# A change to a kernel

A Trainium2 kernel in Tile. Each change is traced through the code before it is run; then its result is given, and at the end why.

## The inputs

From the reference program:

~~~python
D_MODEL = 1024
BATCH = 1
SEQ = 2048
DEPTH = 1
CONV_CH = 512
CONV_WIDTH = 31
N_HEADS = 8
N_KV_HEADS = 2
HEAD_DIM = 64
WINDOW = 128
ATTN_BLOCK = 128
N_GROUPS = 4
EXPERTS_PER_GROUP = 8
N_EXPERTS = N_GROUPS * EXPERTS_PER_GROUP
EXPERT_TOP_K = 2
D_FF_EXPERT = 512
MOE_BLOCK = 128
NORM_EPS = 1e-6
Q_DIM = N_HEADS * HEAD_DIM
KV_DIM = N_KV_HEADS * HEAD_DIM
IN_COLS = 2 * CONV_CH + Q_DIM + 2 * KV_DIM + 2 * D_MODEL
kernel_name = "hybrid_conv_swa_sink_alibi_hiermoe"
_drawn_inputs = setup_inputs
def setup_inputs(seed: int = 0) -> dict:
    key = jax.random.key(seed)
    ks = jax.random.split(key, 24)
    f32 = jnp.float32
    def nrm(k, shape, scale):
        return jax.random.normal(k, shape, f32) * scale
    L = DEPTH
    return {
        "x": jax.random.normal(ks[0], (BATCH, SEQ, D_MODEL), f32),
        "g_mix": 1.0 + nrm(ks[1], (L, D_MODEL), 0.02),
        "w_in": nrm(ks[2], (L, D_MODEL, IN_COLS), D_MODEL ** -0.5),
        "w_dw": nrm(ks[3], (L, CONV_WIDTH, 1, CONV_CH), CONV_WIDTH ** -0.5),
        "b_dw": nrm(ks[4], (L, CONV_CH), 0.02),
        "ln_conv_g": 1.0 + nrm(ks[5], (L, CONV_CH), 0.02),
        "ln_conv_b": nrm(ks[6], (L, CONV_CH), 0.02),
        "sinks": nrm(ks[7], (L, N_HEADS), 0.5),
        "w_conv_out": nrm(ks[8], (L, CONV_CH, D_MODEL), CONV_CH ** -0.5),
        "w_attn_out": nrm(ks[9], (L, Q_DIM, D_MODEL), Q_DIM ** -0.5),
        "w_out": nrm(ks[10], (L, D_MODEL, D_MODEL), D_MODEL ** -0.5),
        "g_ffn": 1.0 + nrm(ks[11], (L, D_MODEL), 0.02),
        "w_group": nrm(ks[12], (L, D_MODEL, N_GROUPS), D_MODEL ** -0.5),
        "b_group": nrm(ks[13], (L, N_GROUPS), 0.01),
        "w_expert": nrm(ks[14], (L, D_MODEL, N_EXPERTS), D_MODEL ** -0.5),
        "b_expert": nrm(ks[15], (L, N_EXPERTS), 0.01),
        "w_gate": nrm(ks[16], (L, N_EXPERTS, D_MODEL, D_FF_EXPERT), D_MODEL ** -0.5),
        "w_up": nrm(ks[17], (L, N_EXPERTS, D_MODEL, D_FF_EXPERT), D_MODEL ** -0.5),
        "w_down": nrm(ks[18], (L, N_EXPERTS, D_FF_EXPERT, D_MODEL), D_FF_EXPERT ** -0.5),
        "g_final": 1.0 + nrm(ks[19], (D_MODEL,), 0.02),
    }
def setup_inputs(seed=0):
    import zlib
    import numpy as np
    out = dict(_drawn_inputs(seed))
    spreads = {}
    factors = {'g_mix': 3.146,
     'ln_conv_g': 10.199,
     'ln_conv_b': 11.262,
     'sinks': 37.742,
     'b_group': 24.378,
     'b_expert': 18.337,
     'g_final': 8.059,
     'b_dw': 6.489,
     'g_ffn': 4.526}
    for name, (base, spread) in spreads.items():
        noise = np.random.default_rng([zlib.crc32(name.encode()), seed]).standard_normal(out[name].shape)
        drawn = base * np.exp(spread * noise) if base else spread * noise
        out[name] = __import__('jax').numpy.asarray(drawn.astype(out[name].dtype))
    for name, factor in factors.items():
        out[name] = (out[name] * factor).astype(out[name].dtype)
    return out
~~~

## The kernel

This version passes the check below.

~~~python
from contextlib import ExitStack
import concourse.bass as bass
import concourse.tile as tile
from concourse import mybir
from concourse._compat import with_exitstack
from concourse.masks import make_identity
F32 = mybir.dt.float32
F32R = mybir.dt.float32r
BF16 = mybir.dt.bfloat16
I32 = mybir.dt.int32
AF = mybir.ActivationFunctionType
OP = mybir.AluOpType
AX = mybir.AxisListType
ENG = mybir.EngineType
PSUM = bass.MemoryType.PSUM
T, D = 2048, 1024
CC, CW = 512, 31
NH, HD, WIN = 8, 64, 128
NG, EG, NE = 4, 8, 32
FF = 512
EPS = 1e-6
TC = 512
NCH = T // TC
NT = TC // 128
RAW, WBUF, AHEAD = 5, 17, 5
FIXED = 2
NBMAX = T // 128
KD = D // 128
BIG = 1.0e30
def _f(ap):
    return ap.bitcast(F32)
def rsqrt(nc, pool, x, shape, scale, tag):
    V = nc.vector
    v = pool.tile(shape, F32, name=tag + "v")
    V.tensor_scalar(v, x, scale, EPS, op0=OP.mult, op1=OP.add)
    r = pool.tile(shape, F32, name=tag + "r")
    nc.scalar.activation(r, v, AF.Sqrt)
    V.reciprocal(r, r)
    V.tensor_tensor(v, v, r, OP.mult)
    V.tensor_tensor(v, v, r, OP.mult)
    V.tensor_scalar(v, v, -0.5, 1.5, op0=OP.mult, op1=OP.add)
    V.tensor_tensor(r, r, v, OP.mult)
    return r
class Dense:
    def __init__(self, tc, ctx, con, a, d):
        self.tc, self.nc, self.con, self.a, self.d = tc, tc.nc, con, a, d
        ec = ctx.enter_context
        self.xn = ec(tc.tile_pool(name="xn", bufs=1))
        self.gm = ec(tc.tile_pool(name="gm", bufs=24))
        self.raw = ec(tc.tile_pool(name="draw", bufs=3))
        self.whi = ec(tc.tile_pool(name="dwhi", bufs=3))
        self.wlo = ec(tc.tile_pool(name="dwlo", bufs=3))
        self.wk = ec(tc.tile_pool(name="dwk", bufs=1))
        self.sm = ec(tc.tile_pool(name="dsm", bufs=2))
        self.ps = ec(tc.tile_pool(name="dps", bufs=1, space=PSUM))
        wk = self.wk
        self.hist = wk.tile([128, 4, CW - 1], F32, name="hist")
        self.nc.vector.memset(self.hist, 0.0)
        self.khi, self.klo, self.vhi, self.vlo = [
            wk.tile([128, 128 + TC], F32R, name=n) for n in ("khi", "klo", "vhi", "vlo")]
        self.xhi, self.xlo = [self.xn.tile([128, KD, TC], F32R, name=n) for n in ("xhi", "xlo")]
        self.qhi, self.qlo = [wk.tile([128, 4, TC], F32R, name=n) for n in ("qhi", "qlo")]
    def unit(self, dt=F32):
        return self.gm.tile([128, CW - 1 + TC], dt, name="gm")
    def scratch(self):
        return self.wk.tile([128, TC], F32, name="sg", bufs=3)
    def mm(self):
        return self.ps.tile([128, 512], F32, name="mm", bufs=4)
    def tp(self):
        return self.ps.tile([128, 512], F32, name="tp", bufs=2)
    def split(self, hi, lo, src):
        self.nc.scalar.copy(hi, src)
        self.nc.vector.tensor_sub(lo, src, _f(hi))
    def weights(self, parts):
        raw = self.raw.tile([128, 1024], F32, name="raw")
        for dst, src in parts:
            self.nc.sync.dma_start(dst(raw), src)
        hi = self.whi.tile([128, 1024], F32R, name="whi")
        lo = self.wlo.tile([128, 1024], F32R, name="wlo")
        self.split(hi, lo, raw)
        return hi, lo
    def wcols(self, w, c0):
        src = w.rearrange("(k p) c -> p k c", p=128)[:, :, c0:c0 + 128]
        return self.weights([(lambda r: r.rearrange("p (k c) -> p k c", c=128), src)])
    def prod3(self, out, ws, xs):
        n = len(ws)
        for k in range(n):
            (wh, wl), (xh, xl) = ws[k], xs[k]
            for i, (w, x) in enumerate(((wh, xh), (wh, xl), (wl, xh))):
                self.nc.tensor.matmul(out, w, x, start=k == 0 and i == 0, stop=k == n - 1 and i == 2)
    def rstd(self, ss, n, cnt):
        return rsqrt(self.nc, self.sm, ss, [128, n], 1.0 / cnt, "rs")
    def norm_in(self, c):
        nc, con = self.nc, self.con
        for i in range(NT):
            x = self.wk.tile([128, D], F32, name="x", bufs=2)
            nc.sync.dma_start(x, self.a.x[c * TC + i * 128:c * TC + (i + 1) * 128, :])
            sq = self.scratch().bitcast(BF16)
            ss = self.sm.tile([128, 1], F32, name="ss")
            nc.scalar.activation(sq, x, AF.Square, accum_out=ss)
            rs = self.rstd(ss, 1, D)
            nc.vector.scalar_tensor_tensor(x, x, rs, con.gmix, op0=OP.mult, op1=OP.mult)
            for s in range(2):
                p = self.tp()
                for k in range(4):
                    nc.tensor.transpose(p[:, k * 128:(k + 1) * 128], x[:, (4 * s + k) * 128:(4 * s + k + 1) * 128],
                                        con.ident)
                dst = (slice(None), slice(4 * s, 4 * s + 4), slice(i * 128, (i + 1) * 128))
                self.split(self.xhi[dst], self.xlo[dst], p.rearrange("p (k t) -> p k t", t=128))
        self.xT = [(self.xhi[:, k, :], self.xlo[:, k, :]) for k in range(KD)]
    def proj(self, c0=None, w=None):
        if w is None:
            w = self.wcols(self.a.w_in, c0)
        hi, lo = w
        p = self.mm()
        self.prod3(p, [(hi[:, k * 128:(k + 1) * 128], lo[:, k * 128:(k + 1) * 128]) for k in range(KD)], self.xT)
        return p
    def conv_in(self, c, t):
        nc = self.nc
        pg = self.proj(CC + t * 128)
        sg = self.scratch()
        nc.scalar.activation(sg, pg, AF.Sigmoid)
        self.behind(self.CONV_STEP)
        pa = self.proj(t * 128)
        v = self.unit()
        nc.gpsimd.tensor_copy(v[:, 0:CW - 1], self.hist[:, t, :])
        nc.vector.tensor_mul(v[:, CW - 1:], pa, sg)
        nc.gpsimd.tensor_copy(self.hist[:, t, :], v[:, TC:])
        self.behind(self.CONV_STEP)
        if t == 0:
            self.acc = []
        self.bg.append(self.conv(t, v))
    CONV_STEP = 5
    def behind(self, n):
        while n and self.bg:
            try:
                next(self.bg[0])
                n -= 1
            except StopIteration:
                self.bg.pop(0)
    def qkv(self, c):
        nc, con = self.nc, self.con
        win = self.a.w_in.rearrange("(k p) c -> p k c", p=128)
        q0 = 2 * CC
        if c:
            for t in (self.khi, self.klo, self.vhi, self.vlo):
                nc.scalar.copy(t[:, 0:128], _f(t[:, TC:]))
        p = self.proj(q0 + 512)
        self.split(self.khi[:, 128:], self.klo[:, 128:], p)
        self.behind(self.CONV_STEP)
        p = self.proj(q0 + 640)
        vc = self.scratch()
        nc.scalar.copy(vc, p)
        pv = self.tp()
        for i in range(NT):
            nc.tensor.transpose(pv[:, i * 128:(i + 1) * 128], vc[:, i * 128:(i + 1) * 128], con.ident)
        self.split(self.vhi[:, 128:], self.vlo[:, 128:], pv)
        self.behind(self.CONV_STEP)
        for j in range(4):
            parts = []
            for s in range(2):
                cs = q0 + (j + 4 * s) * HD
                parts.append((lambda r, s=s: r.rearrange("p (k c) -> p k c", c=128)[:, :, s * HD:(s + 1) * HD],
                              win[:, :, cs:cs + HD]))
            p = self.proj(w=self.weights(parts))
            nc.scalar.activation(self.qhi[:, j, :], p, AF.Copy, scale=HD ** -0.5)
            nc.vector.scalar_tensor_tensor(self.qlo[:, j, :], p, HD ** -0.5, _f(self.qhi[:, j, :]),
                                           op0=OP.mult, op1=OP.subtract)
            self.behind(self.CONV_STEP)
    def conv(self, t, v):
        nc, con = self.nc, self.con
        a = self.unit()[:, :TC]
        self.acc.append(a)
        nc.vector.tensor_scalar(a, v[:, 0:TC], con.cw[:, t, 0:1], con.cw[:, t, CW:CW + 1], op0=OP.mult, op1=OP.add)
        yield
        for j in range(1, CW):
            nc.vector.scalar_tensor_tensor(a, v[:, j:j + TC], con.cw[:, t, j:j + 1], a, op0=OP.mult, op1=OP.add)
            yield
    def conv_norm(self, c):
        nc, con = self.nc, self.con
        pm = self.mm()
        for t in range(4):
            nc.tensor.matmul(pm, con.mean, self.acc[t], start=t == 0, stop=t == 3)
        for t in range(4):
            nc.vector.tensor_sub(self.acc[t], self.acc[t], pm)
        pv = self.mm()
        for t in range(4):
            sq = self.scratch()
            nc.scalar.activation(sq, self.acc[t], AF.Square)
            nc.tensor.matmul(pv, con.mean, sq, start=t == 0, stop=t == 3)
        rs, t2 = self.scratch(), self.scratch()
        nc.scalar.activation(rs, pv, AF.Sqrt, bias=con.eps)
        nc.vector.reciprocal(rs, rs)
        nc.scalar.activation(t2, rs, AF.Square)
        nc.vector.scalar_tensor_tensor(t2, pv, EPS, t2, op0=OP.add, op1=OP.mult)
        nc.vector.tensor_scalar(t2, t2, -0.5, 1.5, op0=OP.mult, op1=OP.add)
        nc.vector.tensor_mul(rs, rs, t2)
        self.y = []
        for t in range(4):
            a = self.acc[t]
            nc.vector.tensor_mul(a, a, rs)
            nc.scalar.activation(a, a, AF.Silu, bias=con.cw[:, t, CW + 2:CW + 3], scale=con.cw[:, t, CW + 1:CW + 2])
            hi, lo = self.unit(F32R)[:, :TC], self.unit(F32R)[:, :TC]
            self.split(hi, lo, a)
            self.y.append((hi, lo))
    def gate(self, j):
        g = []
        for s in range(2):
            p = self.proj(2 * CC + 768 + s * D + j * 128)
            t = self.unit()[:, :TC]
            self.nc.scalar.activation(t, p, AF.Sigmoid)
            g.append(t)
            self.behind(self.CONV_STEP)
        self.gates.append(g)
    def attend(self, c, n, kv):
        nc, con, wk, sm = self.nc, self.con, self.wk, self.sm
        first = c == 0 and n == 0
        k0 = 128 if first else 0
        ps_ = slice(64 * kv, 64 * kv + 64)
        qs = slice(n * 128, n * 128 + 128)
        ks = slice(n * 128 + k0, n * 128 + 256)
        S = wk.tile([128, 4, 256], F32, name="h", bufs=NT)
        sink = con.sinks[:, kv * 4:kv * 4 + 4]
        m = sm.tile([128, 4], F32, name="m")
        for pair in range(2):
            p = self.ps.tile([128, 2, 256], F32, name="sc", bufs=2)
            for hh in range(2):
                j = pair * 2 + hh
                ops = ((self.qhi, self.khi), (self.qhi, self.klo), (self.qlo, self.khi))
                for i, (q, k) in enumerate(ops):
                    nc.tensor.matmul(p[:, hh, k0:], q[ps_, j, qs], k[ps_, ks], start=i == 0, stop=i == 2)
            for hh in range(2):
                j = pair * 2 + hh
                nc.vector.tensor_tensor_reduce(S[:, j, k0:], p[:, hh, k0:], con.bias[:, kv * 4 + j, k0:], 1.0,
                                               sink[:, j:j + 1], OP.add, OP.max, m[:, j:j + 1])
        nm = sm.tile([128, 4], F32, name="nm")
        nc.vector.tensor_scalar(nm, m, -1.0, None, op0=OP.mult)
        den = sm.tile([128, 4], F32, name="den")
        for j in range(4):
            nc.scalar.activation(S[:, j, k0:], S[:, j, k0:], AF.Exp, bias=nm[:, j:j + 1], accum_out=den[:, j:j + 1])
        es = sm.tile([128, 4], F32, name="es")
        nc.vector.tensor_tensor(es, sink, nm, OP.add)
        nc.scalar.activation(es, es, AF.Exp)
        nc.vector.tensor_tensor(den, den, es, OP.add)
        rd = sm.tile([128, 4], F32, name="rd")
        nc.vector.reciprocal(rd, den)
        for j in range(4):
            nc.vector.tensor_scalar(S[:, j, k0:], S[:, j, k0:], rd[:, j:j + 1], None, op0=OP.mult)
        PT = {}
        for kb in range(1 if first else 0, 2):
            p = self.tp()
            for j in range(4):
                nc.tensor.transpose(p[:, j * 128:(j + 1) * 128], S[:, j, kb * 128:(kb + 1) * 128], con.ident)
            hi = wk.tile([128, 512], F32R, name="phi", bufs=2)
            lo = wk.tile([128, 512], F32R, name="plo", bufs=2)
            self.split(hi, lo, p)
            PT[kb] = (hi, lo)
        o = self.mm()
        kbs = sorted(PT)
        self.prod3(o, [(self.vhi[:, (n + kb) * 128:(n + kb + 1) * 128], self.vlo[:, (n + kb) * 128:(n + kb + 1) * 128])
                       for kb in kbs], [PT[kb] for kb in kbs])
        src = o[ps_, :].rearrange("p (j q) -> p j q", q=128)
        self.split(self.qhi[ps_, :, qs], self.qlo[ps_, :, qs], src)
    def merge_attn(self, c):
        nc = self.nc
        wao = self.a.w_attn_out.rearrange("(s j p) c -> s p j c", s=2, p=HD)
        for j in range(0, KD, 2):
            cs = slice(j * 128, (j + 2) * 128)
            r3 = lambda r: r.rearrange("p (k c) -> p k c", c=256)
            hi, lo = self.weights([(lambda r: r3(r)[0:64], wao[0, :, :, cs]), (lambda r: r3(r)[64:128], wao[1, :, :, cs])])
            for s in range(2):
                p = self.mm()
                self.prod3(p, self.wtiles(hi, lo, s), [(self.qhi[:, k, :], self.qlo[:, k, :]) for k in range(4)])
                ga = self.gates[j + s][1]
                nc.vector.tensor_mul(ga, ga, p)
    @staticmethod
    def wtiles(hi, lo, s):
        return [(hi[:, k * 256 + s * 128:k * 256 + (s + 1) * 128], lo[:, k * 256 + s * 128:k * 256 + (s + 1) * 128])
                for k in range(4)]
    def merge_conv(self, c):
        nc = self.nc
        wco = self.a.w_conv_out.rearrange("(k p) c -> p k c", p=128)
        self.mg = []
        for j in range(0, KD, 2):
            cs = slice(j * 128, (j + 2) * 128)
            hi, lo = self.weights([(lambda r: r.rearrange("p (k c) -> p k c", c=256), wco[:, :, cs])])
            for s in range(2):
                p = self.mm()
                self.prod3(p, self.wtiles(hi, lo, s), self.y)
                gc, ga = self.gates[j + s]
                nc.vector.tensor_mul(p, gc, p)
                nc.vector.tensor_add(p, ga, p)
                mh, ml = self.unit(F32R)[:, :TC], self.unit(F32R)[:, :TC]
                self.split(mh, ml, p)
                self.mg.append((mh, ml))
    def out_proj(self, c):
        nc, con, wk = self.nc, self.con, self.wk
        hs = []
        for i in range(NT):
            h = wk.tile([128, D], F32, name="h", bufs=NT)
            nc.sync.dma_start(h, self.a.x[c * TC + i * 128:c * TC + (i + 1) * 128, :])
            hs.append(h)
        wo = self.a.w_out.rearrange("(k p) c -> p k c", p=128)
        for q in range(4):
            cs = slice(q * 256, (q + 1) * 256)
            ws = []
            for s in range(2):
                hi, lo = self.weights([(lambda r: r.rearrange("p (k c) -> p k c", c=256), wo[:, 4 * s:4 * s + 4, cs])])
                ws += [(hi[:, k * 256:(k + 1) * 256], lo[:, k * 256:(k + 1) * 256]) for k in range(4)]
            for i in range(NT):
                p = self.mm()
                ts = slice(i * 128, (i + 1) * 128)
                self.prod3(p[:, :256], [(mh[:, ts], ml[:, ts]) for mh, ml in self.mg], ws)
                nc.vector.tensor_add(hs[i][:, cs], hs[i][:, cs], p[:, :256])
        ss = self.sm.tile([128, NT], F32, name="ss")
        for i in range(NT):
            rows = slice(c * TC + i * 128, c * TC + (i + 1) * 128)
            nc.sync.dma_start(self.d.h[rows, :], hs[i])
            sq = self.scratch().bitcast(BF16)
            nc.scalar.activation(sq, hs[i], AF.Square, accum_out=ss[:, i:i + 1])
        rs = self.rstd(ss, NT, D)
        for i in range(NT):
            rows = slice(c * TC + i * 128, c * TC + (i + 1) * 128)
            nc.vector.scalar_tensor_tensor(hs[i], hs[i], rs[:, i:i + 1], con.gffn, op0=OP.mult, op1=OP.mult)
            nc.sync.dma_start(self.d.xn2[rows, :], hs[i])
        self.hs = hs
    def router(self, c):
        nc, con, wk, sm = self.nc, self.con, self.wk, self.sm
        pl = self.mm()
        for k in range(KD):
            p = self.tp()
            for i in range(NT):
                nc.tensor.transpose(p[:, i * 128:(i + 1) * 128], self.hs[i][:, k * 128:(k + 1) * 128], con.ident)
            hi = wk.tile([128, 512], F32R, name="phi", bufs=2)
            lo = wk.tile([128, 512], F32R, name="plo", bufs=2)
            self.split(hi, lo, p)
            nc.tensor.matmul(pl, con.wr[:, k, :], hi, start=k == 0, stop=False)
            nc.tensor.matmul(pl, con.wr[:, k, :], lo, start=False, stop=k == KD - 1)
        lt = self.scratch()
        nc.scalar.copy(lt, pl)
        pt = self.tp()
        for i in range(NT):
            nc.tensor.matmul(pt[:, i * 36:(i + 1) * 36], lt[:, i * 128:(i + 1) * 128], con.sel, start=True, stop=True)
        L = sm.tile([128, NT, 36], F32, name="L", bufs=1)
        ptv = pt[:, 0:NT * 36].rearrange("p (i e) -> p i e", e=36)
        nc.vector.tensor_tensor(L, ptv, con.br.unsqueeze(1).to_broadcast([128, NT, 36]), OP.add)
        self.route(c, L)
    def route(self, c, L):
        nc, con, sm = self.nc, self.con, self.sm
        V = nc.vector
        def t(name, *s, dt=F32):
            return sm.tile([128, NT] + list(s), dt, name=name, bufs=1)
        def bc(ap, n):
            return ap.unsqueeze(2).to_broadcast([128, NT, n])
        def io(ap, n):
            return ap[:, 0:n].unsqueeze(1).to_broadcast([128, NT, n])
        def argmax(x, n, tag):
            mx = t(tag + "m")
            V.tensor_reduce(mx, x, AX.X, OP.max)
            eq = t(tag + "q", n)
            V.tensor_tensor(eq, x, bc(mx, n), OP.is_equal)
            V.tensor_tensor(eq, eq, io(con.iom, n), OP.mult)
            ix = t(tag + "i")
            V.tensor_reduce(ix, eq, AX.X, OP.min)
            oh = t(tag + "o", n)
            V.tensor_tensor(oh, io(con.iom, n), bc(ix, n), OP.is_equal)
            return mx, ix, oh
        gl = L[:, :, 0:NG]
        gmx, gix, goh = argmax(gl, NG, "g")
        gs = t("gs", NG)
        V.tensor_tensor(gs, gl, bc(gmx, NG), OP.subtract)
        nc.scalar.activation(gs, gs, AF.Exp)
        pg = t("pg")
        V.tensor_reduce(pg, gs, AX.X, OP.add)
        V.reciprocal(pg, pg)
        em = t("em", NG, EG)
        el = L[:, :, NG:].rearrange("p i (g e) -> p i g e", e=EG)
        for i in range(NT):
            V.tensor_tensor(em[:, i], el[:, i], goh[:, i, :].unsqueeze(2).to_broadcast([128, NG, EG]), OP.mult)
        ei = t("ei", EG)
        V.tensor_reduce(ei, em.rearrange("p i g e -> p i e g"), AX.X, OP.add)
        m1, i1, o1 = argmax(ei, EG, "a")
        e2 = t("e2", EG)
        V.scalar_tensor_tensor(e2, o1, -BIG, ei, op0=OP.mult, op1=OP.add)
        m2, i2, _ = argmax(e2, EG, "b")
        ex = t("ex")
        V.tensor_tensor(ex, m2, m1, OP.subtract)
        nc.scalar.activation(ex, ex, AF.Exp)
        r = t("r")
        V.tensor_scalar(r, ex, 1.0, None, op0=OP.add)
        V.reciprocal(r, r)
        V.tensor_tensor(r, r, pg, OP.mult)
        ent = t("ent", 2, 2, dt=I32)
        w = _f(ent)
        V.tensor_copy(w[:, :, 0, 1], r)
        V.tensor_tensor(w[:, :, 1, 1], r, ex, OP.mult)
        nc.gpsimd.iota(ent[:, :, :, 0], pattern=[[128, NT], [0, 2]], base=c * TC, channel_multiplier=1)
        eid = t("eid", 2)
        gb = t("gb")
        V.tensor_scalar(gb, gix, float(EG), float(32 * EG + 32), op0=OP.mult, op1=OP.add)
        V.tensor_tensor(eid[:, :, 0], gb, i1, OP.add)
        V.tensor_tensor(eid[:, :, 1], gb, i2, OP.add)
        oh = t("oh", 2, NE)
        for k in range(2):
            V.tensor_tensor(oh[:, :, k, :], con.io32k.unsqueeze(1).to_broadcast([128, NT, NE]), bc(eid[:, :, k], NE),
                            OP.is_equal)
        A = t("A", NE, dt=BF16)
        V.tensor_tensor(A, oh[:, :, 0, :], oh[:, :, 1, :], OP.add)
        pp = self.tp()
        for i in range(NT):
            o = pp[:, i * NE:(i + 1) * NE]
            nc.tensor.matmul(o, con.tri, A[:, i, :], start=True, stop=i == 0)
            for i2_ in range(i):
                nc.tensor.matmul(o, con.one, A[:, i2_, :], start=False, stop=i2_ == i - 1)
        o = pp[:, NT * NE:(NT + 1) * NE]
        for i in range(NT):
            nc.tensor.matmul(o, con.one, A[:, i, :], start=i == 0, stop=i == NT - 1)
        pos = t("pos", NE)
        V.tensor_tensor(pos, pp[:, 0:NT * NE].rearrange("p (i e) -> p i e", e=NE),
                        con.run.unsqueeze(1).to_broadcast([128, NT, NE]), OP.add)
        V.tensor_tensor(con.run, con.run, o, OP.add)
        for k in range(2):
            V.tensor_tensor(oh[:, :, k, :], oh[:, :, k, :], pos, OP.mult)
        sp = t("sp", 2)
        V.tensor_reduce(sp, oh, AX.X, OP.add)
        si = t("si", 2, dt=I32)
        V.tensor_copy(si, sp)
        V.tensor_scalar(si, si, 7, None, op0=OP.arith_shift_right)
        sh = t("sh", 2)
        V.tensor_copy(sh, si)
        rw = t("rw", 2)
        V.tensor_scalar(rw, eid, float(NBMAX), None, op0=OP.mult)
        V.scalar_tensor_tensor(rw, sp, float(NE * NBMAX), rw, op0=OP.mult, op1=OP.add)
        V.scalar_tensor_tensor(rw, sh, float(1 - 128 * NE * NBMAX), rw, op0=OP.mult, op1=OP.add)
        ri = t("ri", 2, dt=I32)
        V.tensor_copy(ri, rw)
        for i in range(NT):
            for k in range(2):
                st = nc.gpsimd.indirect_dma_start(
                    out=self.d.slots, out_offset=bass.IndirectOffsetOnAxis(ap=ri[:, i, k:k + 1], axis=0),
                    in_=ent[:, i, k, :], in_offset=None)
                for o in self.d.scat:
                    self.tc.declare_no_dep(st.ins, o.ins, reason="rows of another assignment")
                self.d.scat.append(st)
    def run(self):
        self.bg = []
        self.norm_in(0)
        for c in range(NCH):
            self.gates = []
            for t in range(0 if c == 0 else 2, 4):
                self.conv_in(c, t)
            self.qkv(c)
            for i in range(8):
                self.gate(i)
                if i == 6:
                    self.behind(1000)
                    self.conv_norm(c)
                self.attend(c, i // 2, i % 2)
            self.merge_attn(c)
            self.merge_conv(c)
            if c + 1 < NCH:
                self.norm_in(c + 1)
            self.out_proj(c)
            if c + 1 < NCH:
                for t in range(2):
                    self.conv_in(c + 1, t)
            self.router(c)
class Moe:
    def __init__(self, tc, ctx, con, a, d):
        self.tc, self.nc, self.con, self.a, self.d = tc, tc.nc, con, a, d
        self.order = dict((i, i) for i in range(FIXED))
        ec = ctx.enter_context
        self.raw = ec(tc.tile_pool(name="raw", bufs=RAW, reuse_waits="tile"))
        self.w = ec(tc.tile_pool(name="w", bufs=WBUF, reuse_waits="tile"))
        wk = self.wk = ec(tc.tile_pool(name="mwk", bufs=1, reuse_waits="tile"))
        self.ps = ec(tc.tile_pool(name="mps", bufs=1, space=PSUM))
        self.W, self.sl, self.code = {}, {}, {}
    def setup(self):
        wk = self.wk
        self.h = wk.tile([128, FF], F32, name="h")
        self.pidx = wk.tile([128, 1], I32, name="pidx")
        self.xb = [wk.tile([128, D], F32, name=f"xb{i}") for i in range(2)]
        self.xe = [wk.tile([128, D], F32, name=f"xe{i}") for i in range(2)]
        for t in self.xb + self.xe:
            self.nc.gpsimd.memset(t, 0.0)
    def split(self, hi, lo, src):
        self.nc.scalar.copy(hi, src)
        self.nc.vector.tensor_sub(lo, src, _f(hi))
    def of(self, ap, i):
        e = self.order[i]
        return ap[e] if isinstance(e, int) else ap[bass.ds(e, 1)].rearrange("o r c -> (o r) c")
    def fetch(self, i, cs):
        out = []
        for c in cs if i < NE else ():
            r = self.raw.tile([128, 1024], F32, name="r")
            if c < KD:
                src = self.of((self.a.w_gate, self.a.w_up)[c % 2], i).rearrange("(k p) c -> p k c", p=128)
                self.nc.sync.dma_start(r.rearrange("p (k c) -> p k c", c=FF), src[:, c // 2 * 2:c // 2 * 2 + 2, :])
            else:
                src = self.of(self.a.w_down, i)
                self.nc.sync.dma_start(r, src[(c - KD) * 128:(c - KD + 1) * 128, :])
            w = self.w.tile([128, 2, 1024], F32R, name="w")
            self.W.setdefault(i, {})[c] = (w[:, 0, :], w[:, 1, :])
            out.append((w, r))
        return out
    def halve(self, ws):
        for w, r in ws:
            self.split(w[:, 0, :], w[:, 1, :], r)
    def load(self, i, cs):
        self.halve(self.fetch(i, cs))
    def load_slots(self, i):
        if i >= NE:
            return
        t = self.wk.tile([128, NBMAX, 2], I32, name="sl", bufs=4)
        sv = self.d.slots.rearrange("(p c) w -> p c w", p=128)
        self.code[i] = v = self.nc.values_load(self.row[0:1, i:i + 1], min_val=0, max_val=NE * NBMAX + NE - 1)
        if i not in self.order:
            self.order[i] = v % NE
        e = self.order[i]
        self.nc.sync.dma_start(t, sv[:, e * NBMAX:(e + 1) * NBMAX, :] if isinstance(e, int)
                               else sv[:, bass.ds(e * NBMAX, NBMAX), :])
        self.sl[i] = t
    def col(self, i, b):
        return self.sl[i][:, b, 0:1], _f(self.sl[i][:, b, 1:2])
    def gather(self, idx, xg):
        self.nc.gpsimd.indirect_dma_start(
            out=xg, out_offset=None, in_=self.d.xn2, in_offset=bass.IndirectOffsetOnAxis(ap=idx, axis=0),
            bounds_check=T - 1, oob_is_err=False)
    def px(self, base):
        return self.ps.tile([128, 512], F32, name="pxb" if base else "pxe", bufs=2)
    def pend_h(self, base):
        nc = self.nc
        ph = self.px(base)
        for f in range(4):
            nc.tensor.transpose(ph[:, f * 128:(f + 1) * 128], self.h[:, f * 128:(f + 1) * 128], self.con.ident)
        hi = self.wk.tile([128, 512], F32R, name="hThi")
        lo = self.wk.tile([128, 512], F32R, name="hTlo")
        self.split(hi, lo, ph)
        return hi, lo
    def down(self, W, hT):
        nc = self.nc
        py = [self.ps.tile([128, 512], F32, name=f"py{s}", bufs=1) for s in range(2)]
        for f in range(4):
            fs = slice(f * 128, (f + 1) * 128)
            whi, wlo = W[KD + f]
            for i, (h, w) in enumerate(((hT[0], whi), (hT[0], wlo), (hT[1], whi))):
                for s in range(2):
                    nc.tensor.matmul(py[s], h[:, fs], w[:, s * 512:(s + 1) * 512], start=f == 0 and i == 0,
                                     stop=f == 3 and i == 2)
        return py
    def scatter(self, py):
        y = self.wk.tile([128, D], F32, name="y", bufs=1)
        for s in range(2):
            self.nc.scalar.copy(y[:, s * 512:(s + 1) * 512], py[s])
        self.nc.gpsimd.indirect_dma_start(
            out=self.d.h, out_offset=bass.IndirectOffsetOnAxis(ap=self.pidx, axis=0), in_=y, in_offset=None,
            compute_op=OP.add)
    def block(self, e, col, xg, pend, rest=(), mid=None, after=None, base=False):
        nc, con = self.nc, self.con
        tag = "b" if base else "e"
        xhi = self.wk.tile([128, D], F32R, name="xh" + tag)
        xlo = self.wk.tile([128, D], F32R, name="xl" + tag)
        def tx(s):
            pt = self.px(base)
            for k in range(4):
                nc.tensor.transpose(pt[:, k * 128:(k + 1) * 128], xg[:, (4 * s + k) * 128:(4 * s + k + 1) * 128],
                                    con.ident)
            ss = slice(s * 512, (s + 1) * 512)
            self.split(xhi[:, ss], xlo[:, ss], pt)
        pg = self.ps.tile([128, FF], F32, name="pg", bufs=1)
        pu = self.ps.tile([128, FF], F32, name="pu", bufs=1)
        def gate_up(k0, k1):
            W = self.W[e]
            for x, part in ((xhi, 0), (xhi, 1), (xlo, 0)):
                for k in range(k0, k1):
                    st, sp = k == 0 and x is xhi and part == 0, k == KD - 1 and x is xlo
                    for p, c in ((pg, 0), (pu, 1)):
                        w = W[k // 2 * 2 + c][part]
                        nc.tensor.matmul(p, x[:, k * 128:(k + 1) * 128], w[:, k % 2 * FF:(k % 2 + 1) * FF],
                                         start=st, stop=sp)
        tx(0)
        tx(1)
        gate_up(0, 2)
        self.load(e, rest[:1])
        hT = self.pend_h(base) if pend is not None else None
        self.load(e, rest[1:KD - AHEAD])
        gate_up(2, 4)
        self.load(e, rest[KD - AHEAD:])
        if mid:
            mid()
        py = self.down(pend, hT) if pend is not None else None
        if after:
            after()
        if pend is not None:
            self.scatter(py)
        gate_up(4, KD)
        sg = self.wk.tile([128, FF], F32, name="sgm")
        nc.scalar.activation(sg, pg, AF.Silu)
        nc.vector.scalar_tensor_tensor(self.h, sg, col[1], pu, op0=OP.mult, op1=OP.mult)
        nc.gpsimd.tensor_copy(self.pidx, col[0])
    def run(self):
        tc, nc = self.tc, self.nc
        self.load_slots(0)
        self.load_slots(1)
        self.gather(self.col(0, 0)[0], self.xb[0])
        for e in range(NE):
            v = self.code[e]
            more = v > NE + NE - 1
            for case in tc.Switch({ENG.Pool: more}, 2):
                if case == 1:
                    self.gather(self.col(e, 1)[0], self.xe[1])
            if e + 1 < NE:
                self.gather(self.col(e + 1, 0)[0], self.xb[(e + 1) % 2])
            nxt = []
            def after():
                nxt.extend(self.fetch(e + 1, range(AHEAD)))
                for case in tc.Switch({ENG.Activation: more, ENG.DVE: more}, 2):
                    if case == 0:
                        self.halve(nxt)
            self.block(e, self.col(e, 0), self.xb[e % 2], self.W.get(e - 1), range(AHEAD, 12),
                       lambda: self.load_slots(e + 2), after, True)
            self.W.pop(e - 1, None)
            self.extra(e, 1, v, nxt)
        self.scatter(self.down(self.W[NE - 1], self.pend_h(True)))
    def extra(self, e, b, v, nxt):
        tc = self.tc
        with tc.If(v > b * NE + NE - 1):
            if b < 4:
                self.gather(self.col(e, b + 1)[0], self.xe[(b + 1) % 2])
                self.block(e, self.col(e, b), self.xe[b % 2], self.W[e], mid=lambda: self.halve(nxt))
                self.extra(e, b + 1, v, ())
            else:
                with tc.For_i(4, v // NE) as i:
                    cc = self.wk.tile([128, 2], I32, name="cc")
                    self.nc.gpsimd.tensor_copy(cc, self.sl[e][:, bass.ds(i, 1), :].rearrange("p a b -> p (a b)"))
                    self.gather(cc[:, 0:1], self.xe[0])
                    self.block(e, (cc[:, 0:1], _f(cc[:, 1:2])), self.xe[0], self.W[e])
def expert_order(tc, pool, con, pt):
    nc = tc.nc
    V = nc.vector
    big = float(NE)
    kr = pool.tile([128, NE], F32, name="kr")
    V.scalar_tensor_tensor(kr, con.run, big, con.io32k, op0=OP.mult, op1=OP.add)
    V.tensor_tensor(kr, kr, con.late, OP.mult)
    nc.tensor.transpose(pt[0:NE, 0:NE], kr[0:NE, :], con.ident[0:NE, 0:NE])
    kc = pool.tile([NE, NE], F32, name="kc")
    V.tensor_copy(kc, pt[0:NE, 0:NE])
    gt = pool.tile([NE, NE], F32, name="gt")
    rk = pool.tile([NE, 4], F32, name="rk")
    V.tensor_tensor(gt, kr[0:NE, :], kc, OP.is_gt)
    V.tensor_reduce(rk[:, 0:1], gt, AX.X, OP.add)
    last = float(NE - FIXED - 1)
    V.tensor_scalar(rk[:, 1:2], rk[:, 0:1], 2.0, float(FIXED), op0=OP.mult, op1=OP.add)
    V.tensor_scalar(rk[:, 2:3], rk[:, 0:1], -2.0, 2.0 * last + 1.0 + FIXED, op0=OP.mult, op1=OP.add)
    V.tensor_tensor(rk[:, 1:2], rk[:, 1:2], rk[:, 2:3], OP.min)
    V.tensor_tensor(rk[:, 1:2], rk[:, 1:2], con.pid[0:NE, 0:1], OP.subtract)
    V.tensor_tensor(rk[:, 1:2], rk[:, 1:2], con.pid[0:NE, 1:2], OP.mult)
    V.tensor_tensor(rk[:, 1:2], rk[:, 1:2], con.pid[0:NE, 0:1], OP.add)
    q = pool.tile([NE, NE], F32, name="q")
    V.tensor_scalar(q, con.io32k[0:NE, :], rk[:, 1:2], None, op0=OP.is_equal)
    nbi = pool.tile([128, NE], I32, name="nbi")
    nbf = pool.tile([128, NE], F32, name="nbf")
    V.tensor_scalar(nbf, con.run, 127.0, None, op0=OP.add)
    V.tensor_copy(nbi, nbf)
    V.tensor_scalar(nbi, nbi, 7, None, op0=OP.arith_shift_right)
    V.tensor_copy(nbf, nbi)
    nc.tensor.transpose(pt[0:NE, NE:2 * NE], nbf[0:NE, :], con.ident[0:NE, 0:NE])
    nbc = pool.tile([NE, 1], F32, name="nbc")
    V.tensor_copy(nbc, pt[0:NE, NE:NE + 1])
    V.scalar_tensor_tensor(nbc, nbc, big, con.pid[0:NE, 0:1], op0=OP.mult, op1=OP.add)
    nc.tensor.matmul(pt[0:1, 64:64 + NE], nbc, q, start=True, stop=True)
    row = pool.tile([1, NE], I32, name="row")
    V.tensor_copy(row, pt[0:1, 64:96])
    return row
class NS:
    pass
def constants(tc, ctx, a):
    nc = tc.nc
    con = NS()
    p = ctx.enter_context(tc.tile_pool(name="con", bufs=1))
    con.pool = p
    con.ident = p.tile([128, 128], F32, name="ident")
    make_identity(nc, con.ident)
    con.eps = p.tile([128, 1], F32, name="eps")
    nc.vector.memset(con.eps, EPS)
    con.io32k = p.tile([128, NE], F32, name="io32k")
    nc.gpsimd.iota(con.io32k, pattern=[[1, NE]], base=0, channel_multiplier=0, allow_small_or_imprecise_dtypes=True)
    con.late = p.tile([128, NE], F32, name="late")
    nc.vector.memset(con.late, 1.0)
    nc.vector.memset(con.late[:, 0:FIXED], -1.0)
    con.pid = p.tile([128, 2], F32, name="pid")
    nc.gpsimd.iota(con.pid[:, 0:1], pattern=[[0, 1]], base=0, channel_multiplier=1, allow_small_or_imprecise_dtypes=True)
    nc.vector.tensor_scalar(con.pid[:, 1:2], con.pid[:, 0:1], float(FIXED), None, op0=OP.is_ge)
    con.run = p.tile([128, NE], F32, name="run")
    nc.vector.memset(con.run, 0.0)
    return con
def dense_constants(tc, ctx, con, a, dn):
    nc = tc.nc
    p = ctx.enter_context(tc.tile_pool(name="dcon", bufs=1))
    con.mean = p.tile([128, 128], F32, name="mean")
    nc.vector.memset(con.mean, 1.0 / CC)
    con.one = p.tile([128, 128], BF16, name="one")
    nc.vector.memset(con.one, 1.0)
    con.tri = p.tile([128, 128], BF16, name="tri")
    nc.gpsimd.affine_select(con.tri, con.one, [[1, 128]], OP.is_gt, 0.0, base=0, channel_multiplier=-1)
    con.bias = p.tile([128, NH, 2 * WIN], BF16, name="bias")
    con.iom = p.tile([128, EG], F32, name="iom")
    nc.gpsimd.iota(con.iom, pattern=[[1, EG]], base=-32, channel_multiplier=0, allow_small_or_imprecise_dtypes=True)
    con.sel = p.tile([128, 36], F32, name="sel")
    nc.vector.tensor_copy(con.sel, con.ident[:, 0:36])
    nc.vector.tensor_add(con.sel, con.sel, con.ident[:, 36:72])
    con.gffn = p.tile([128, D], F32, name="gffn")
    nc.scalar.dma_start(con.gffn, a.g_ffn.to_broadcast([128, D]))
    con.sinks = p.tile([128, NH], F32, name="sinks")
    nc.scalar.dma_start(con.sinks, a.sinks.to_broadcast([128, NH]))
    con.br = p.tile([128, 36], F32, name="br")
    nc.scalar.dma_start(con.br[:, 0:NG], a.b_group.to_broadcast([128, NG]))
    nc.scalar.dma_start(con.br[:, NG:], a.b_expert.to_broadcast([128, NE]))
    con.cw = p.tile([128, 4, CW + 3], F32, name="cw")
    con.gmix = p.tile([128, D], F32, name="gmix")
    nc.scalar.dma_start(con.gmix, a.g_mix.to_broadcast([128, D]))
    con.wr = p.tile([128, KD, 128], F32R, name="wr")
    rel = dn.scratch()[:, 0:2 * WIN]
    nc.gpsimd.iota(rel, pattern=[[-1, 2 * WIN]], base=WIN, channel_multiplier=1, allow_small_or_imprecise_dtypes=True)
    nc.gpsimd.affine_select(rel, rel, [[-1, 2 * WIN]], OP.is_ge, BIG, base=WIN, channel_multiplier=1)
    nc.gpsimd.affine_select(rel, rel, [[1, 2 * WIN]], OP.is_gt, BIG, base=0, channel_multiplier=-1)
    for h in range(NH):
        nc.vector.tensor_scalar(con.bias[:, h, :], rel, -2.0 ** (-8.0 * (h + 1) / NH), None, op0=OP.mult)
    rows = dn.scratch()[0:CW + 3, :]
    nc.scalar.dma_start(rows[0:CW, :], a.w_dw)
    nc.scalar.dma_start(rows[CW:CW + 1, :], a.b_dw)
    nc.scalar.dma_start(rows[CW + 1:CW + 2, :], a.ln_conv_g)
    nc.scalar.dma_start(rows[CW + 2:CW + 3, :], a.ln_conv_b)
    for t in range(4):
        pc = dn.tp()[:, 0:CW + 3]
        nc.tensor.transpose(pc, rows[:, t * 128:(t + 1) * 128], con.ident[0:CW + 3, 0:CW + 3])
        nc.vector.tensor_copy(con.cw[:, t, :], pc)
    wr = dn.scratch()[:, 0:KD * 36].rearrange("p (k c) -> p k c", c=36)
    nc.scalar.dma_start(wr[:, :, 0:NG], a.w_group.rearrange("(k p) c -> p k c", p=128))
    nc.scalar.dma_start(wr[:, :, NG:], a.w_expert.rearrange("(k p) c -> p k c", p=128))
    z = dn.scratch()[:, 0:KD * 56].rearrange("p (k c) -> p k c", c=56)
    nc.vector.memset(z, 0.0)
    nc.vector.tensor_copy(con.wr[:, :, 72:128], z)
    nc.vector.tensor_copy(con.wr[:, :, 0:36], wr)
    nc.vector.tensor_sub(con.wr[:, :, 36:72], wr, _f(con.wr[:, :, 0:36]))
@with_exitstack
def block_kernel(ctx, tc, x, g_mix, w_in, w_dw, b_dw, ln_conv_g, ln_conv_b, sinks, w_conv_out, w_attn_out, w_out,
                 g_ffn, w_group, b_group, w_expert, b_expert, w_gate, w_up, w_down, g_final, out, dbg=None):
    nc = tc.nc
    a = NS()
    a.x, a.g_mix, a.w_in, a.w_dw = x[0], g_mix, w_in[0], w_dw.rearrange("o w i c -> (o w i) c")
    a.b_dw, a.ln_conv_g, a.ln_conv_b, a.sinks = b_dw, ln_conv_g, ln_conv_b, sinks
    a.w_conv_out, a.w_attn_out, a.w_out = w_conv_out[0], w_attn_out[0], w_out[0]
    a.g_ffn, a.w_group, a.b_group, a.w_expert, a.b_expert = g_ffn, w_group[0], b_group, w_expert[0], b_expert
    a.w_gate, a.w_up, a.w_down = w_gate[0], w_up[0], w_down[0]
    d = NS()
    d.h = nc.dram_tensor("h_scratch", [T + 128, D], F32, kind="Internal").ap()
    d.xn2 = nc.dram_tensor("xn2_scratch", [T, D], F32, kind="Internal").ap()
    d.slots = nc.dram_tensor("slot_scratch", [128 * NE * NBMAX, 2], I32, kind="Internal").ap()
    d.scat = []
    con = constants(tc, ctx, a)
    sv = d.slots.rearrange("(p c) w -> p c w", p=128)
    with tc.tile_pool(name="init", bufs=1) as ip:
        e = ip.tile([128, NE * NBMAX, 2], I32, name="empty")
        nc.vector.memset(e, 0)
        nc.gpsimd.iota(e[:, :, 0], pattern=[[0, NE * NBMAX]], base=T, channel_multiplier=1)
        nc.scalar.dma_start(sv, e)
        z = ip.tile([128, D], F32, name="zero")
        nc.vector.memset(z, 0.0)
        nc.scalar.dma_start(d.h[T:T + 128, :], z)
    with ExitStack() as dctx:
        dn = Dense(tc, dctx, con, a, d)
        dense_constants(tc, dctx, con, a, dn)
        dn.run()
    with ExitStack() as mctx:
        mo = mctx.enter_context(tc.tile_pool(name="ord", bufs=1))
        m = Moe(tc, mctx, con, a, d)
        m.load(0, range(5))
        m.setup()
        m.row = expert_order(tc, mo, con, m.ps.tile([128, 512], F32, name="pxe", bufs=2))
        with tc.manual_schedule(engines={ENG.PE, ENG.Activation, ENG.DVE, ENG.Pool}):
            m.run()
    fp = ctx.enter_context(tc.tile_pool(name="fin", bufs=4))
    fc = ctx.enter_context(tc.tile_pool(name="finc", bufs=1))
    gf = fc.tile([128, D], F32, name="gf")
    nc.scalar.dma_start(gf, g_final.unsqueeze(0).to_broadcast([128, D]))
    for i in range(T // 128):
        rows = slice(i * 128, (i + 1) * 128)
        t = fp.tile([128, D], F32, name="ft")
        nc.sync.dma_start(t, d.h[rows, :])
        sq = fp.tile([128, D], F32, name="fsq", bufs=2)
        ss = fp.tile([128, 1], F32, name="fss")
        nc.scalar.activation(sq, t, AF.Square, accum_out=ss)
        rs = rsqrt(nc, fp, ss, [128, 1], 1.0 / D, "f")
        nc.vector.scalar_tensor_tensor(t, t, rs, gf, op0=OP.mult, op1=OP.mult)
        nc.sync.dma_start(out[0, rows, :], t)
_INS = ['x', 'g_mix', 'w_in', 'w_dw', 'b_dw', 'ln_conv_g', 'ln_conv_b', 'sinks', 'w_conv_out', 'w_attn_out', 'w_out',
        'g_ffn', 'w_group', 'b_group', 'w_expert', 'b_expert', 'w_gate', 'w_up', 'w_down', 'g_final']
_OUTS = [((1, 2048, 1024), 'float32')]
def kernel(**inputs):
    import numpy as _np
    import concourse.bacc as _bacc
    import concourse.tile as _tile
    from concourse import mybir as _mybir
    from concourse.bass_utils import run_bass_kernel_spmd as _run
    nc = _bacc.Bacc("TRN2", target_bir_lowering=False, num_devices=1)
    arrays, args = {}, []
    for name in _INS:
        arr = _np.ascontiguousarray(inputs[name])
        arrays[f"in_{name}_dram"] = arr
        args.append(nc.dram_tensor(f"in_{name}_dram", arr.shape, _mybir.dt.from_np(arr.dtype), kind="ExternalInput").ap())
    for i, (shape, dtype) in enumerate(_OUTS):
        dt = _mybir.dt.from_np(_np.dtype(dtype))
        args.append(nc.dram_tensor(f"out_{i}_dram", shape, dt, kind="ExternalOutput").ap())
    with _tile.TileContext(nc) as tc:
        block_kernel(tc, *args)
    r = _run(nc, [arrays], core_ids=[0])
    return r.results[0]["out_0_dram"]
~~~

## The check

Each version is built for the chip and then run in the instruction-level simulator with its race detector on. The run must end, and the outputs must be finite and agree with the reference within bounds. A version can fail by a data race, a semaphore race, a deadlock, NaN or inf, wrong values, a read of memory that it has not written, or a refusal by the build. The simulator fills memory that was never written with NaN and refuses most reads of bytes that still belong to an earlier tile. Tile gives a tile its slot at its first write; tiles of one tag take their slots in the order in which the code first writes them, while other ready work may be reordered; a deadlock over slots is found when the kernel is built.

## Change 1, to the kernel above

~~~diff
--- before.py
+++ after.py
@@ -22,7 +22,7 @@
 TC = 512
 NCH = T // TC
 NT = TC // 128
-RAW, WBUF, AHEAD = 5, 17, 5
+RAW, WBUF, AHEAD = 4, 18, 6
 FIXED = 2
 NBMAX = T // 128
 KD = D // 128
@@ -479,9 +479,9 @@
         wk = self.wk
         self.h = wk.tile([128, FF], F32, name="h")
         self.pidx = wk.tile([128, 1], I32, name="pidx")
-        self.xb = [wk.tile([128, D], F32, name=f"xb{i}") for i in range(2)]
-        self.xe = [wk.tile([128, D], F32, name=f"xe{i}") for i in range(2)]
-        for t in self.xb + self.xe:
+        self.xb = wk.tile([128, D], F32, name="xb")
+        self.xe = wk.tile([128, D], F32, name="xe")
+        for t in (self.xb, self.xe):
             self.nc.gpsimd.memset(t, 0.0)
     def split(self, hi, lo, src):
         self.nc.scalar.copy(hi, src)
@@ -581,9 +581,9 @@
         tx(0)
         tx(1)
         gate_up(0, 2)
-        self.load(e, rest[:1])
+        self.load(e, rest[:2])
         hT = self.pend_h(base) if pend is not None else None
-        self.load(e, rest[1:KD - AHEAD])
+        self.load(e, rest[2:KD - AHEAD])
         gate_up(2, 4)
         self.load(e, rest[KD - AHEAD:])
         if mid:
@@ -602,23 +602,25 @@
         tc, nc = self.tc, self.nc
         self.load_slots(0)
         self.load_slots(1)
-        self.gather(self.col(0, 0)[0], self.xb[0])
+        self.gather(self.col(0, 0)[0], self.xb)
         for e in range(NE):
             v = self.code[e]
             more = v > NE + NE - 1
             for case in tc.Switch({ENG.Pool: more}, 2):
                 if case == 1:
-                    self.gather(self.col(e, 1)[0], self.xe[1])
-            if e + 1 < NE:
-                self.gather(self.col(e + 1, 0)[0], self.xb[(e + 1) % 2])
+                    self.gather(self.col(e, 1)[0], self.xe)
             nxt = []
+            def early():
+                self.load_slots(e + 2)
+                if e + 1 < NE:
+                    self.gather(self.col(e + 1, 0)[0], self.xb)
             def after():
                 nxt.extend(self.fetch(e + 1, range(AHEAD)))
                 for case in tc.Switch({ENG.Activation: more, ENG.DVE: more}, 2):
                     if case == 0:
                         self.halve(nxt)
-            self.block(e, self.col(e, 0), self.xb[e % 2], self.W.get(e - 1), range(AHEAD, 12),
-                       lambda: self.load_slots(e + 2), after, True)
+            self.block(e, self.col(e, 0), self.xb, self.W.get(e - 1), range(AHEAD, 12),
+                       early, after, True)
             self.W.pop(e - 1, None)
             self.extra(e, 1, v, nxt)
         self.scatter(self.down(self.W[NE - 1], self.pend_h(True)))
@@ -626,15 +628,17 @@
         tc = self.tc
         with tc.If(v > b * NE + NE - 1):
             if b < 4:
-                self.gather(self.col(e, b + 1)[0], self.xe[(b + 1) % 2])
-                self.block(e, self.col(e, b), self.xe[b % 2], self.W[e], mid=lambda: self.halve(nxt))
+                def mid():
+                    self.gather(self.col(e, b + 1)[0], self.xe)
+                    self.halve(nxt)
+                self.block(e, self.col(e, b), self.xe, self.W[e], mid=mid)
                 self.extra(e, b + 1, v, ())
             else:
                 with tc.For_i(4, v // NE) as i:
                     cc = self.wk.tile([128, 2], I32, name="cc")
                     self.nc.gpsimd.tensor_copy(cc, self.sl[e][:, bass.ds(i, 1), :].rearrange("p a b -> p (a b)"))
-                    self.gather(cc[:, 0:1], self.xe[0])
-                    self.block(e, (cc[:, 0:1], _f(cc[:, 1:2])), self.xe[0], self.W[e])
+                    self.gather(cc[:, 0:1], self.xe)
+                    self.block(e, (cc[:, 0:1], _f(cc[:, 1:2])), self.xe, self.W[e])
 def expert_order(tc, pool, con, pt):
     nc = tc.nc
     V = nc.vector
@@ -775,7 +779,7 @@
     with ExitStack() as mctx:
         mo = mctx.enter_context(tc.tile_pool(name="ord", bufs=1))
         m = Moe(tc, mctx, con, a, d)
-        m.load(0, range(5))
+        m.load(0, range(AHEAD))
         m.setup()
         m.row = expert_order(tc, mo, con, m.ps.tile([128, 512], F32, name="pxe", bufs=2))
         with tc.manual_schedule(engines={ENG.PE, ENG.Activation, ENG.DVE, ENG.Pool}):
~~~

### Trace

**Step 1. Hunks in order.**
1. `RAW, WBUF, AHEAD = 4, 18, 6`, before `5, 17, 5`. Tag `r` has 4 slots of 4 KiB, tag `w` 18 of 8 KiB, and 6 chunks are fetched ahead.
2. `setup`: `xb` and `xe` become one tile each, 4 KiB apiece, zeroed by Pool.
3. `block`: the loads are split as `rest[:2]`, `rest[2:KD - AHEAD]`, `rest[KD - AHEAD:]`.
4. `run`: the gather for expert e+1 moves from before `block` into `early`, passed as `mid`.
5. `extra`: the gather for block b+1 moves into `mid`, ahead of `halve(nxt)`; the loop uses the single `xe`.
6. The opening load becomes `m.load(0, range(AHEAD))`.

**Step 2. Space and the `rest` slices.** Per partition: `w` +8 KiB, `r` -4 KiB, `xb`/`xe` -8 KiB, so the total falls by 4 KiB. No PSUM tile changes.

With `rest = range(6, 12)`, the slices are chunks 6, 7; then `rest[2:2]`, empty; then 8 to 11. All twelve chunks are loaded once. `gate_up(4, KD)` reads `W[4]` to `W[7]`; chunks 4 and 5 come from the ahead fetch, 6 and 7 from `rest[:2]`. An extra block has `rest=()`, and all its slices are empty. Indices are sound.

**Step 3. Does the `w` ring fit in 18?** Expert 0 takes slots 0 to 5 for chunks 0 to 5, then 6 to 11 for the rest. Expert 1's ahead chunks take 12 to 17. In block 1, chunks 6 to 11 of expert 1 reuse slots 0 to 5, holding expert 0's chunks 0 to 5; their last readers are the `gate_up` calls of block 0 and its extras, all earlier in the code. Expert 2's ahead chunks take slots 6 to 11, holding expert 0's chunks 6 to 11. The down chunks 8 to 11 are last read by `self.down(pend, hT)` in block 1, which precedes `after()`. Expert e+1's six and expert e's twelve make exactly 18. At e=31 `fetch` returns an empty list through `if i < NE else ()`. The `w` tag closes.

**Step 4. Single `xb`.** Could the moved gather overwrite rows that block e still transposes? The reads are `xg[:, ...]` in `tx(0)` and `tx(1)`, both before `mid()`. Tile orders the later Pool write behind those PE reads (a tracked WAR), and PE needs nothing from the gather until the next block's `tx`. The index `self.col(e + 1, 0)` comes from `load_slots(e+1)`, made one iteration earlier; for e=0 it is the explicit `self.load_slots(1)`. The zeroing covers rows that `bounds_check` skips. The closure over `e` is called in its own iteration. Nothing is read unwritten here.

**Step 5. Single `xe`.** Block 1's rows are gathered in the Pool Switch when `more` holds. In `extra(e, 1)`, the `tx` calls read `xe`, then `mid` gathers block 2 into it. The next `extra` reads that. At b=3 the gather for block 4 lands in `xe`, then the loop gathers each `i` from 4 again, before its own `tx`. A skipped index leaves finite stale rows, which the gate column multiplies as before with its zero weight. Orders are again write after read on one tracked tile. This closes.

**Step 6. Opening load with four raw slots.** `fetch` issues six DMAs to six `r` tiles before `halve` reads any. DMAs 0 to 3 take the four slots. DMA 4 waits until `split` of raw 0 has read it. That split needs only DMA 0 and a `w` slot, and sits on ACT and DVE outside any control flow, before `manual_schedule` begins. The stated rule lets other ready work be reordered past the blocked first write. So raw 0 is halved, DMA 4 enters, raw 1 is halved, DMA 5 enters. No cycle here.

**Step 7. The loads inside `block`.** `load(e, rest[:2])` needs two raw slots; `load(e, rest[2:])` needs four: chunks 8 to 11 fit in four slots once earlier raws are halved. In block 0 all earlier raws are halved by straight-line code, so these clear.

**Step 8. `after()` with four raw slots.** The lines are
`nxt.extend(self.fetch(e + 1, range(AHEAD)))`
and then
`for case in tc.Switch({ENG.Activation: more, ENG.DVE: more}, 2): if case == 0: self.halve(nxt)`.
For e=0 the raw tiles are R0 to R5 for expert 1. Question: who frees the slot that R4 needs?

The tag has four slots. First writes come in code order, so R0 to R3 occupy all four, after the halves of chunks 8 to 11 have freed them. R4 needs the release of one of R0 to R3, and R5 another. The readers of R0 are `self.split(w[:, 0, :], w[:, 1, :], r)` inside case 0 of the Switch, and again `self.halve(nxt)` in the `mid` of `extra(e, 1)`, inside `tc.If(v > b * NE + NE - 1)`. A release depends on all accessors of a tile, so R0's release comes after both of these.

The `mid` in that If also splits R4 and R5. Those reads need the DMAs of R4 and R5. So: DMA of R4 waits for the release of R0; the release of R0 follows the If in `extra(e, 1)`; that If contains a read of R4; that read waits for the DMA of R4. This is a cycle.

**Step 9. Can reordering break it as in step 6?** There the split of R0 could run alone. Here a conditional body is scheduled as one discrete unit, its instructions not interleaved with those outside, and the DMAs of R4 and R5 lie outside, in `after()` before the Switch. The Switch unit alone holds all six splits, so it cannot half run, let the outside DMA in and go on. Even if the Switch could, the second reader in the If keeps R0 unreleased.

Is any other free slot possible? R1, R2, R3 have the same readers as R0. With five slots and five ahead the fetch fitted exactly; with four slots and six ahead it falls two short. `reuse_waits="tile"` in the pool line names how reuse is waited for; its definition is not printed, but no form of waiting yields a slot whose readers come after the writer's own reader.

**Step 10. Remaining places.** `sl` keeps four slots for at most experts e to e+2. PSUM tags and `py` order are unaltered. `mid` in `extra` for b≥2 halves `()`, nothing. No new operand type appears, and every gather stays on Pool into SBUF.

**Step 11. Weighing.** The single `xb` and `xe`, the slices and the 18-slot `w` ring hold. The raw ring does not: six ahead fetches must coexist until conditional halves, and four slots exist. It is met at e=0, on every schedule, during the build's slot allocation, independently of input values. The forecast is a slot deadlock found at build.

Verdict before the run: it deadlocks (chance of passing: 4 in 100).

### Result

The version deadlocked.

~~~text
DeadlockException: Deadlock detected!
Tile r_11831 (needed by I-11832, InstDMACopy from kernel.py::498) is waiting for a slot of tag 'r' (without tag= or offset=, a tile's tag is its name) of pool 'raw' (bufs=4); all of that tag's slots are held by r_11819, r_11822, r_11825, r_11828.
If the tiles on a line above must be live at the same time, raise bufs= for their tag or give some of them another tag.
  line 819, in kernel: with _tile.TileContext(nc) as tc:
~~~

## Trying a fix

Step 8 found it: r_11831 is a fifth raw tile, and r_11819, r_11822, r_11825, r_11828 hold all slots of `bufs=4`. `self.fetch(e + 1, range(AHEAD))` needs six slots before the conditional `halve(nxt)` calls; `RAW` must equal 6, keeping `AHEAD` at 6.

~~~diff
--- before.py
+++ after.py
@@ -23,5 +23,5 @@
 NCH = T // TC
 NT = TC // 128
-RAW, WBUF, AHEAD = 4, 18, 6
+RAW, WBUF, AHEAD = 6, 18, 6
 FIXED = 2
 NBMAX = T // 128
~~~

Six raw tiles now coexist until both conditional halves, as five did before. The new risk is space. Counted from the printed tiles, the expert phase takes about 211,392 bytes per partition, 8 KiB more than the failing version. That is under about 208 KiB and under the dense phase's roughly 212,096, which already fits. The 18 `w` slots and the single `xb` and `xe` look sound; an unseen ordering fault remains possible. Chance of passing: 86 in 100.

The patched version passed the check.

The pass confirms that six raw slots clear the deadlock with eighteen `w` slots and six chunks ahead, and that the tiles fit; it does not test each buffer change alone, and the patched version was not run on a chip. "`RAW` must equal 6" is too strong: this cure needs at least six. It cures the fault, gives up the smaller raw ring, and also covers the opening `m.load(0, range(AHEAD))`.

## Why change 1 failed

A slot is released only after all readers of its tile, and a conditional body is scheduled as one unit. So a body that reads both a slot's holder and a tile that is first written before the body, outside it, and can get only that slot can never free it. The rule comes from Tile's release and conditional scheduling. Before the change, `RAW, WBUF, AHEAD = 5, 17, 5` gave each chunk fetched in `after` its own raw slot.

On a chip. The build stops while the instructions are being ordered, so no program exists and nothing reaches a chip.

The trace in hindsight. Steps 8 and 9 decided it, and both hold: the first finds the shortfall of slots, the second closes the escape through reordering. The recounts agree with a net fall of 4 KiB per partition for the change; the patched version instead stands 4 KiB above the original kernel.

The results settle that tag `r` of pool `raw` was short. They do not settle that the claimant belongs to e=0, as step 11 says, since the message names no expert. Step 6's clearance of the opening load rests on the reordering rule. No run tests it apart from `after`, because the patch gives both places six slots. The bodies of `reuse_waits` and `manual_schedule` are left out.

To carry over. When a change raises the number of chunks fetched ahead or lowers the slots of their tag, compare the two counts at each fetch whose tiles are read in a conditional body, even if they have other readers too. If the fetch stands before the body and outside it, and one such body reads both the tiles that hold all the slots and one still waiting for a slot, nothing can free the slot.
